# A change to a kernel

A Trainium2 kernel in raw Bass for eight cores. Each change is traced through the code before it is run; then its result is given, and at the end why.

## The reference

~~~python
import math
import jax, jax.numpy as jnp
from jax import lax
import numpy as np
D_MODEL = 2048
BATCH = 4
SEQ = 4096
DEPTH = 1
CHUNK = 64
Q_BLOCK = 128
EPS = 1e-6
NEG_INF = -1e30
ROPE_THETA = 10000.0
MLA_HEADS = 8
Q_LORA = 512
KV_LORA = 256
QK_NOPE = 128
QK_ROPE = 64
V_HEAD = 128
MLA_WIDTH = MLA_HEADS * V_HEAD
FOX_HEADS = 8
FOX_HEAD_DIM = 128
FOX_WIDTH = FOX_HEADS * FOX_HEAD_DIM
MIX_WIDTH = MLA_WIDTH + FOX_WIDTH
IN_SPLITS = (Q_LORA, KV_LORA, QK_ROPE, FOX_WIDTH, FOX_WIDTH, FOX_WIDTH, FOX_HEADS)
IN_DIM = sum(IN_SPLITS)
FFN_HIDDEN = ((8 * D_MODEL // 3 + 255) // 256) * 256
kernel_name = "hybrid_mla_fox_parallel_heads"
def rms_norm(x, g):
    xf = x.astype(jnp.float32)
    y = xf * lax.rsqrt(jnp.mean(xf * xf, axis=-1, keepdims=True) + EPS)
    return y.astype(x.dtype) * g
def apply_rope(x, cos, sin):
    half = x.shape[-1] // 2
    x1, x2 = x[..., :half], x[..., half:]
    return jnp.concatenate([x1 * cos - x2 * sin, x2 * cos + x1 * sin], axis=-1)
def block_attention(q, k, v, scale, causal_unit, log_decay=None):
    B, H, S, _ = q.shape
    dv = v.shape[-1]
    n_blocks = S // Q_BLOCK
    key_unit = jnp.arange(S) // causal_unit
    def one_block(i):
        start = i * Q_BLOCK
        q_i = lax.dynamic_slice_in_dim(q, start, Q_BLOCK, axis=2)
        t = start + jnp.arange(Q_BLOCK)
        s = jnp.einsum('bhqd,bhkd->bhqk', q_i, k).astype(jnp.float32) * scale
        if log_decay is not None:
            c_i = lax.dynamic_slice_in_dim(log_decay, start, Q_BLOCK, axis=2)
            s = s + c_i[..., :, None] - log_decay[..., None, :]
        allowed = key_unit[None, :] <= (t // causal_unit)[:, None]
        s = jnp.where(allowed, s, NEG_INF)
        p = jax.nn.softmax(s, axis=-1).astype(v.dtype)
        return jnp.einsum('bhqk,bhkd->bhqd', p, v)
    out = lax.map(one_block, jnp.arange(n_blocks))
    return out.transpose(1, 2, 0, 3, 4).reshape(B, H, S, dv)
def setup_inputs(seed: int = 0) -> dict:
    key = jax.random.key(seed)
    ks = jax.random.split(key, 20)
    def nrm(k, shape, fan_in):
        return jax.random.normal(k, shape, jnp.float32) * fan_in ** -0.5
    def gain(k, shape):
        return 1.0 + 0.02 * jax.random.normal(k, shape, jnp.float32)
    x = jax.random.normal(ks[0], (BATCH, SEQ, D_MODEL), jnp.float32)
    offset = jax.random.randint(ks[1], (BATCH,), 0, 4096, dtype=jnp.int32)
    positions = (jnp.arange(SEQ, dtype=jnp.int32)[None, :] + offset[:, None]).astype(jnp.int32)
    return {
        "x": x,
        "positions": positions,
        "g_attn_norm": gain(ks[2], (DEPTH, D_MODEL)),
        "w_in": nrm(ks[3], (DEPTH, D_MODEL, IN_DIM), D_MODEL),
        "b_forget": jax.random.uniform(ks[4], (DEPTH, FOX_HEADS), jnp.float32, 1.0, 4.0),
        "g_q_lat": gain(ks[5], (DEPTH, Q_LORA)),
        "w_uq": nrm(ks[6], (DEPTH, Q_LORA, MLA_HEADS * (QK_NOPE + QK_ROPE)), Q_LORA),
        "g_kv_lat": gain(ks[7], (DEPTH, KV_LORA)),
        "w_ukv": nrm(ks[8], (DEPTH, KV_LORA, MLA_HEADS * (QK_NOPE + V_HEAD)), KV_LORA),
        "g_out_mla": gain(ks[9], (DEPTH, MLA_WIDTH)),
        "g_out_fox": gain(ks[10], (DEPTH, FOX_WIDTH)),
        "w_out": nrm(ks[11], (DEPTH, MIX_WIDTH, D_MODEL), MIX_WIDTH),
        "g_ffn_norm": gain(ks[12], (DEPTH, D_MODEL)),
        "w_gate": nrm(ks[13], (DEPTH, D_MODEL, FFN_HIDDEN), D_MODEL),
        "w_up": nrm(ks[14], (DEPTH, D_MODEL, FFN_HIDDEN), D_MODEL),
        "w_down": nrm(ks[15], (DEPTH, FFN_HIDDEN, D_MODEL), FFN_HIDDEN),
        "g_final_norm": gain(ks[16], (D_MODEL,)),
    }
def reference(x, positions, g_attn_norm, w_in, b_forget, g_q_lat, w_uq, g_kv_lat,
              w_ukv, g_out_mla, g_out_fox, w_out, g_ffn_norm, w_gate, w_up, w_down,
              g_final_norm):
    B, S, _ = x.shape
    inv_freq = ROPE_THETA ** (-jnp.arange(0, QK_ROPE, 2, dtype=jnp.float32) / QK_ROPE)
    ang = positions.astype(jnp.float32)[..., None] * inv_freq
    cos = jnp.cos(ang)[:, :, None, :].astype(x.dtype)
    sin = jnp.sin(ang)[:, :, None, :].astype(x.dtype)
    split_idx = list(np.cumsum(IN_SPLITS)[:-1])
    for l in range(DEPTH):
        h = rms_norm(x, g_attn_norm[l])
        proj = h @ w_in[l]
        q_lat, kv_lat, k_rope, fq, fk, fv, f_logit = jnp.split(proj, split_idx, axis=-1)
        q = (rms_norm(q_lat, g_q_lat[l]) @ w_uq[l]).reshape(B, S, MLA_HEADS, QK_NOPE + QK_ROPE)
        q_nope, q_pe = q[..., :QK_NOPE], q[..., QK_NOPE:]
        q_pe = apply_rope(q_pe, cos, sin)
        kv = (rms_norm(kv_lat, g_kv_lat[l]) @ w_ukv[l]).reshape(B, S, MLA_HEADS, QK_NOPE + V_HEAD)
        k_nope, v_mla = kv[..., :QK_NOPE], kv[..., QK_NOPE:]
        k_pe = apply_rope(k_rope[:, :, None, :], cos, sin)
        k_pe = jnp.broadcast_to(k_pe, (B, S, MLA_HEADS, QK_ROPE))
        q_mla = jnp.concatenate([q_nope, q_pe], axis=-1).transpose(0, 2, 1, 3)
        k_mla = jnp.concatenate([k_nope, k_pe], axis=-1).transpose(0, 2, 1, 3)
        v_mla = v_mla.transpose(0, 2, 1, 3)
        o_mla = block_attention(q_mla, k_mla, v_mla, 1.0 / math.sqrt(QK_NOPE + QK_ROPE), CHUNK)
        o_mla = o_mla.transpose(0, 2, 1, 3).reshape(B, S, MLA_WIDTH)
        q_fox = fq.reshape(B, S, FOX_HEADS, FOX_HEAD_DIM).transpose(0, 2, 1, 3)
        k_fox = fk.reshape(B, S, FOX_HEADS, FOX_HEAD_DIM).transpose(0, 2, 1, 3)
        v_fox = fv.reshape(B, S, FOX_HEADS, FOX_HEAD_DIM).transpose(0, 2, 1, 3)
        log_f = jax.nn.log_sigmoid(f_logit.astype(jnp.float32) + b_forget[l].astype(jnp.float32))
        c = jnp.cumsum(log_f.transpose(0, 2, 1), axis=-1)
        o_fox = block_attention(q_fox, k_fox, v_fox, 1.0 / math.sqrt(FOX_HEAD_DIM), 1, c)
        o_fox = o_fox.transpose(0, 2, 1, 3).reshape(B, S, FOX_WIDTH)
        mixed = jnp.concatenate([rms_norm(o_mla, g_out_mla[l]), rms_norm(o_fox, g_out_fox[l])], axis=-1)
        x = x + mixed @ w_out[l]
        h2 = rms_norm(x, g_ffn_norm[l])
        x = x + (jax.nn.silu(h2 @ w_gate[l]) * (h2 @ w_up[l])) @ w_down[l]
    return rms_norm(x, g_final_norm)
~~~

## The kernel

This version passes the check below. Parts that the changes do not touch are left out, as marked.

~~~python
import contextlib
import math
import numpy as np
import concourse.bass as bass
import concourse.mybir as mybir
from concourse.bass_utils import run_bass_kernel_spmd
F32 = mybir.dt.float32
BF16 = mybir.dt.bfloat16
I32 = mybir.dt.int32
U8 = mybir.dt.uint8
AF = mybir.ActivationFunctionType
ALU = mybir.AluOpType
AX = mybir.AxisListType
D = 2048
S = 4096
NB = 32
NO = 16
FF = 5632
NCH = FF // 128
EPS = 1e-6
QSCALE = 1.0 / math.sqrt(192.0)
FSCALE = 1.0 / math.sqrt(128.0)
PI = float(np.pi)
NEG = -1.0e30
ARENA_BYTES = 211968
GROUPED = ("c", "ca", "c2", "c3", "cs", "cq0", "cq1", "pos", "rope", "cb", "cl0", "cl1", "cr0", "cr1", "x0a")
ENGS = ("pe", "act", "dve", "pool", "sp")
class Op:
    __slots__ = ("eng", "fn", "deps", "needed", "count", "dma_sem")
    def __init__(self, eng, fn, dma_sem):
        self.eng = eng
        self.fn = fn
        self.deps = []
        self.needed = False
        self.count = None
        self.dma_sem = dma_sem
def _base(k):
    return k[0] if isinstance(k, tuple) else k
class Prog:
    def __init__(self, nc):
        self.nc = nc
        self.ops = {e: [] for e in ENGS}
        self.state = {}
        self.inherit = {}
        self.touch = {}
        self.last_dma = {}
    def op(self, eng, fn, reads=(), writes=(), dma_sem=None):
        o = Op(eng, fn, dma_sem)
        deps = []
# ... lines 50 to 88 left out
    def emit(self):
# ... lines 90 to 97 left out
        with contextlib.ExitStack() as st:
            sems = {n: st.enter_context(nc.semaphore(n)) for n in all_names}
# ... lines 100 to 138 left out
_DTSZ = {F32: 4, BF16: 2, I32: 4, U8: 1}
class Arena:
    def __init__(self, P, arena_ap):
        self.P = P
        self.a = arena_ap
        self.top = 0
        self.live = []
        self.dead = []
        self.uid = 0
        self.peak = 0
        self.cap = ARENA_BYTES
    def alloc(self, name, shape, dt, parts=128):
        self.uid += 1
        name = "%s#%d" % (name, self.uid)
        n = 1
        for s in shape:
            n *= s
        size = (n * _DTSZ[dt] + 63) // 64 * 64
        off = self.top
        self.top += size
        self.peak = max(self.peak, self.top)
        assert self.top <= self.cap, ("SBUF arena overflow", name, self.top)
        inh = []
        for (nm, o, s) in self.dead:
            if o < off + size and off < o + s:
                inh.extend(self.P.touch.get(nm, {}).values())
        self.P.inherit[name] = inh
        self.live.append((name, off, size))
        v = self.a[0:parts, off:off + n * _DTSZ[dt]].bitcast(dt)
        if len(shape) == 2:
            v = v.rearrange("p (a b) -> p a b", a=shape[0])
        elif len(shape) == 3:
            v = v.rearrange("p (a b c) -> p a b c", a=shape[0], b=shape[1])
        return name, v
    def at(self, name, shape, dt, off):
        self.uid += 1
        name = "%s#%d" % (name, self.uid)
        n = 1
        for s in shape:
            n *= s
        size = n * _DTSZ[dt]
        assert off % 64 == 0 and off + size <= ARENA_BYTES, (name, off, size)
        inh = []
        for (nm, o, s) in self.dead + self.live:
            if o < off + size and off < o + s:
                inh.extend(self.P.touch.get(nm, {}).values())
        self.P.inherit[name] = inh
        self.dead.append((name, off, size))
        v = self.a[:, off:off + size].bitcast(dt)
        if len(shape) == 2:
            v = v.rearrange("p (a b) -> p a b", a=shape[0])
        elif len(shape) == 3:
            v = v.rearrange("p (a b c) -> p a b c", a=shape[0], b=shape[1])
        return name, v
    def mark(self):
        return (self.top, len(self.live))
    def release(self, mark):
        top, nl = mark
        self.dead.extend(self.live[nl:])
        del self.live[nl:]
        self.top = top
def build_program():
    nc = bass.Bass("TRN2", target_bir_lowering=False)
    def din(name, shape, dt=F32):
        return nc.dram_tensor(name, list(shape), dt, kind="ExternalInput").ap()
    xT = din("xT", [8, 128, 16, 512])
    x_own = din("x_own", [S // 2, D])
    pos_d = din("pos", [S], I32)
    w_vf = din("w_vf", [3, 128, 16, 344])
    w_kl = din("w_kl", [128, 16, 384])
    w_ql = din("w_ql", [128, 16, 512])
# ... lines 210 to 233 left out
    out_d = nc.dram_tensor("out", [S // 2, D], F32, kind="ExternalOutput").ap()
    def scratch(name, shape, dt=BF16):
        return nc.dram_tensor(name, list(shape), dt, kind="Internal").ap()
    KTM = scratch("s_ktm", [8, 128, S])
    KTF = scratch("s_ktf", [8, 128, S])
    VM = scratch("s_vm", [S, 1024])
    VF = scratch("s_vf", [S, 1024])
    QTN = scratch("s_qtn", [8, 128, S // 2])
    QTP = scratch("s_qtp", [8, 64, S // 2])
    QTF = scratch("s_qtf", [8, 128, S // 2])
    OTS = scratch("s_ots", [16, 128, S // 2])
    KPE = scratch("s_kpe", [64, S])
    ROPE = scratch("s_rope", [3, 32, S], F32)
    CB = scratch("s_cb", [3, 8, NB, 128])
    KVN = scratch("s_kvn", [8, 128, 2, 512])
    QNT = scratch("s_qnt", [4, 128, 4, 512])
    X1S = scratch("s_x1", [NO, 128, D], F32)
    H2S = scratch("s_h2", [8, 128, 16, 128])
    with contextlib.ExitStack() as es:
        arena_t = es.enter_context(nc.sbuf_tensor("arena", [128, ARENA_BYTES], U8))
        ps_all = es.enter_context(nc.psum_tensor("bank", [128, 4096], F32))[:]
        banks = [ps_all[:, i * 512:(i + 1) * 512] for i in range(8)]
        P = Prog(nc)
        A = Arena(P, arena_t[:])
        BK = [("ps", i) for i in range(8)]
        def bf_bank(i):
            return banks[i][:].bitcast(BF16).rearrange("p (a b) -> p a b", a=8)
        def dma(q, out, in_, reads, writes, sem):
            return P.op(q, lambda e: e.dma_start(out=out, in_=in_), reads=reads, writes=writes, dma_sem=sem)
        def mm(out, lhsT, rhs, start, stop, reads, writes):
            return P.op("pe", lambda e: e.matmul(out, lhsT=lhsT, rhs=rhs, start=start, stop=stop), reads=reads, writes=writes)
        def tr(out, in_, reads, writes):
            return P.op("pe", lambda e: e.transpose(out=out, in_=in_, identity=identb), reads=list(reads) + [k_identb], writes=writes)
        def act(out, in_, func, reads, writes, bias=None, scale=None, accum=None):
            kw = {}
            if bias is not None:
                kw["bias"] = bias
            if scale is not None:
                kw["scale"] = scale
            if accum is not None:
                kw["accum_out"] = accum
            return P.op("act", lambda e: e.activation(out=out, in_=in_, func=func, **kw), reads=reads, writes=writes)
        def amul(out, in_, c, reads, writes):
            return P.op("act", lambda e: e.mul(out=out, in_=in_, mul=c), reads=reads, writes=writes)
        def tcopy(eng, out, in_, reads, writes):
            if eng == "act":
                return P.op("act", lambda e: e.copy(out=out, in_=in_), reads=reads, writes=writes)
            return P.op(eng, lambda e: e.tensor_copy(out=out, in_=in_), reads=reads, writes=writes)
        def tt(eng, out, in0, in1, op, reads, writes):
            return P.op(eng, lambda e: e.tensor_tensor(out=out, in0=in0, in1=in1, op=op), reads=reads, writes=writes)
        def ts(eng, out, in0, s1, s2, op0, op1, reads, writes):
            if s2 is None:
                return P.op(eng, lambda e: e.tensor_scalar(out=out, in0=in0, scalar1=s1, scalar2=None, op0=op0), reads=reads, writes=writes)
            return P.op(eng, lambda e: e.tensor_scalar(out=out, in0=in0, scalar1=s1, scalar2=s2, op0=op0, op1=op1), reads=reads, writes=writes)
        def stt(eng, out, in0, scalar, in1, op0, op1, reads, writes):
            return P.op(eng, lambda e: e.scalar_tensor_tensor(out=out, in0=in0, scalar=scalar, in1=in1, op0=op0, op1=op1), reads=reads, writes=writes)
        def memset(eng, ap, val, writes):
            return P.op(eng, lambda e: e.memset(ap, val), writes=writes)
        def finish():
            P.emit()
            build_program.peak = A.peak
            return nc
# ... lines 296 to 299 left out
        k_hpib, hpib = A.alloc("hpib", [1], F32)
# ... lines 301 to 308 left out
        def rsqrt_mean(ssq_ap, k_ssq, n_feat, out_ap, k_out, width):
            o = cnt_sm[0] % 2
            cnt_sm[0] += 1
            lnv = lnv_all[:, o * 32:o * 32 + width]
            act(lnv, ssq_ap, AF.Ln, [k_ssq, k_epsb], [(k_lnv, o)], bias=epsb, scale=1.0 / n_feat)
            act(out_ap, lnv, AF.Exp, [(k_lnv, o)], [k_out], scale=-0.5)
# ... lines 315 to 318 left out
        k_if, invf = A.alloc("invf", [1], F32)
        k_dlt, dlt = A.alloc("dlt", [2, NO], F32)
        k_gat, gat = A.alloc("gat", [16], F32)
        k_gq, gq = A.alloc("gq", [4], F32)
        k_gkv, gkv = A.alloc("gkv", [2], F32)
# ... lines 324 to 326 left out
        dma("act", dlt, dlt_d.rearrange("p (a n) -> p a n", a=2), [], [k_dlt], "ca")
        dma("act", gq, g_q, [], [k_gq], "ca")
        dma("act", gkv, g_kv, [], [k_gkv], "ca")
        memset("dve", onesb, 1.0, [k_onesb])
        NT = 8
# ... lines 332 to 335 left out
        wvf = wvf.rearrange("p a (k c) -> p a k c", k=16)
        k_wql, wql = A.alloc("wql", [16, 512], BF16)
        off_ql = A.live[-1][1]
        k_wfq, wfq = A.alloc("wfq", [8, 16, 128], BF16)
# ... lines 340 to 351 left out
        k_kst, kst = A.alloc("kst", [4, 512], BF16)
        k_lst, lst = A.alloc("lst", [4, 512], BF16)
        k_fac, fac = A.alloc("fac", [512], F32)
        k_pst, pst = A.alloc("pst", [512], F32)
        k_cs, cs = A.alloc("cs", [512], F32)
        off_fac = A.live[-3][1]
        def rope_tables():
            tb0 = off_fq
            k_pi, pos_i = A.at("pos_i", [1024], I32, tb0)
            k_pf, pos_f = A.at("pos_f", [1024], F32, tb0 + 4096)
            k_t1, t1 = A.at("t1", [1024], F32, tb0 + 8192)
            k_kk, kk_ = A.at("kk", [1024], F32, tb0 + 12288)
            k_cos, cosT = A.at("cosT", [1024], F32, tb0 + 16384)
            k_sin, sinT = A.at("sinT", [1024], F32, tb0 + 20480)
            for q in range(4):
                dma("act", pos_i[q * 32:(q + 1) * 32, :], pos_d[q * 1024:(q + 1) * 1024].partition_broadcast(32), [], [(k_pi, q)], "pos")
            MAGIC = 12582912.0
            C1 = 6.28125
            C2 = 2 * PI - 6.28125
            tcopy("dve", pos_f, pos_i, [(k_pi, q) for q in range(4)], [k_pf])
            ts("dve", pos_f, pos_f, invf, None, ALU.mult, None, [k_pf, k_if], [k_pf])
            ts("dve", t1, pos_f, 1.0 / (2 * PI), MAGIC, ALU.mult, ALU.add, [k_pf], [k_t1])
            ts("dve", kk_, t1, -MAGIC, None, ALU.add, None, [k_t1], [k_kk])
            stt("dve", t1, kk_, -C1, pos_f, ALU.mult, ALU.add, [k_kk, k_pf], [k_t1])
            stt("dve", pos_f, kk_, -C2, t1, ALU.mult, ALU.add, [k_kk, k_t1], [k_pf])
            ts("dve", pos_f, pos_f, -3.1415925, 3.1415925, ALU.max, ALU.min, [k_pf], [k_pf])
            stt("dve", t1, pos_f, -1.0, pos_f, ALU.mult, ALU.max, [k_pf], [k_t1])
            act(cosT, t1, AF.Sin, [k_t1, k_hpib], [k_cos], bias=hpib, scale=-1.0)
            ts("dve", kk_, t1, -PI / 2, None, ALU.add, None, [k_t1], [k_kk])
            stt("dve", t1, kk_, -1.0, kk_, ALU.mult, ALU.max, [k_kk], [k_t1])
            act(sinT, t1, AF.Sin, [k_t1, k_hpib], [k_sin], bias=hpib, scale=-1.0)
            act(kk_, pos_f, AF.Sign, [k_pf], [k_kk])
            tt("dve", sinT, sinT, kk_, ALU.mult, [k_sin, k_kk], [k_sin])
            ts("dve", t1, sinT, -1.0, None, ALU.mult, None, [k_sin], [k_t1])
            for ri, (tl, kt) in enumerate(((cosT, k_cos), (sinT, k_sin), (t1, k_t1))):
                for q in range(4):
                    dma("act", ROPE[ri][:, q * 1024:(q + 1) * 1024], tl[q * 32:(q + 1) * 32, :], [kt], [("ROPE", ri, q)], "rope")
        rope_keys = [("ROPE", ri, q) for ri in range(3) for q in range(4)]
        xst = []
        for c in range(4):
            xst.append(A.at("xst%d" % c, [4, 512], F32, off_fq + 8192 * c))
        for c in range(2):
            xst.append((("xs", c), xs[:, c]))
# ... lines 395 to 398 left out
        def x0_load(t):
            for c in range(4):
                k_, t_ = xst[4 * t + c]
                dma("pool", t_, xT[t][:, c * 4:(c + 1) * 4], [], [k_], "xst%d" % (4 * t + c))
# ... lines 403 to 411 left out
        bkc_ = [0]
        held = set()
        def nbank():
            while bkc_[0] % 7 in held:
                bkc_[0] += 1
            b = bkc_[0] % 7
            bkc_[0] += 1
            return b
        def slot_of(t):
            return t if t < 2 else (t - 1) % 2
        def xbuf(t, c):
            if t < 2:
                return xst[4 * t + c]
            r = c % 2
            return (k_xs, r), xs[:, r]
        def prep_load(t, c):
            k_, t_ = xbuf(t, c)
            dma("sp", t_, xT[t][:, c * 4:(c + 1) * 4], [], [k_], "xs%d" % (c % 2))
        def prep_vec(t, c):
            r = c % 2
            s = slot_of(t)
            kx, xv = xbuf(t, c)
            for kk in range(4):
                k = c * 4 + kk
                ts("dve", hT[:, s, k], xv[:, kk], gat[:, k:k + 1], None, ALU.mult, None, [kx, k_gat], [(k_hT, s, k)])
            xf = xv.rearrange("p a b -> p (a b)")
            act(xf, xf, AF.Square, [kx], [kx])
            x2 = xv.rearrange("p (a b) c -> p a b c", a=2)
            tt("dve", x2[:, 0], x2[:, 0], x2[:, 1], ALU.add, [kx], [kx])
            tt("dve", sq[:, r, 0], xv[:, 0], xv[:, 1], ALU.add, [kx], [(k_sq, r)])
        def prep_pe(t, c):
            r = c % 2
            s = slot_of(t)
            mm(banks[7], onesb, sq[:, r, 0], c == 0, c == 3, [k_onesb, (k_sq, r)], [BK[7]])
            if c == 3:
                act(rbc[:, s], banks[7], AF.Ln, [BK[7], k_epsb], [(k_rbc, s)], bias=epsb, scale=1.0 / D)
                act(rbc[:, s], rbc[:, s], AF.Exp, [(k_rbc, s)], [(k_rbc, s)], scale=-0.5)
        def prep_nat(t):
            s = slot_of(t)
            b = nbank()
            for blk in range(4):
                mm(banks[b][:, blk:blk + 1], rbc[:, s, blk * 128:(blk + 1) * 128], identf[:, 0:1], True, True, [(k_rbc, s), k_identf], [BK[b]])
            tcopy("dve", rnat[:, s], banks[b][:, 0:4], [BK[b]], [(k_rnat, s)])
        def hk(s):
            return [(k_hT, s, k) for k in range(16)]
        sqc = [0]
        def lat_mm(t, w, kws, nch):
            s = slot_of(t)
            bs = []
            for ch in range(nch):
                b = nbank()
                bs.append(b)
                if ch < nch - (nch % 2):
                    held.add(b)
                for k in range(16):
                    mm(banks[b][:, 0:512], w[:, k, ch * 128:(ch + 1) * 128], hT[:, s, k], k == 0, k == 15, [(k_hT, s, k), kws(k)], [BK[b]])
            return bs
        k_zq, zq = k_lst, lst
        def lat_sq(bs):
            for i, b in enumerate(bs):
                act(zq[:, i], banks[b][:, 0:512], AF.Square, [BK[b]], [(k_zq, i)])
        def lat_norm(t, bs, g, k_g, feats, dst, dtag):
            s = slot_of(t)
            nb = len(bs)
            b = nbank()
            for i in range(nb):
                mm(banks[b][:, 0:512], onesb, zq[:, i], i == 0, i == nb - 1, [k_onesb, (k_zq, i)], [BK[b]])
            tt("dve", fac, banks[b][:, 0:512], rbc[:, s], ALU.mult, [BK[b], (k_rbc, s)], [k_fac])
            tt("dve", fac, fac, rbc[:, s], ALU.mult, [k_fac, (k_rbc, s)], [k_fac])
            act(fac, fac, AF.Ln, [k_fac, k_epsb], [k_fac], bias=epsb, scale=1.0 / feats)
            act(fac, fac, AF.Exp, [k_fac], [k_fac], scale=-0.5)
            tt("dve", fac, fac, rbc[:, s], ALU.mult, [k_fac, (k_rbc, s)], [k_fac])
            for i in range(nb):
                stt("dve", lst[:, i], banks[bs[i]][:, 0:512], g[:, i:i + 1], fac, ALU.mult, ALU.mult, [BK[bs[i]], k_g, k_fac], [(k_lst, i)])
            dma("sp", dst, lst[:, 0:nb], [(k_lst, i) for i in range(nb)], [dtag], "lst")
        kc_ = [0]
        def kslot():
            r = kc_[0] % 4
            kc_[0] += 1
            return r
        def u_kl(t):
            cs_load(t)
            bs = lat_mm(t, wkl, lambda k: (k_wkl, k // 4), 3)
            return u_kl2(t, bs)
        def cs_load(t):
            for i, ri in enumerate((0, 0, 2, 1)):
                dma("sp", cs[i * 32:(i + 1) * 32, :], ROPE[ri][:, t * 512:(t + 1) * 512], rope_keys, [(k_cs, i)], "cs")
        def u_kl2(t, bs):
            s = slot_of(t)
            lat_sq(bs[0:2])
            b = bs[2]
            tt("dve", pst[0:64], banks[b][0:64, 0:512], cs[0:64], ALU.mult, [BK[b], (k_cs, 0), (k_cs, 1)], [k_pst])
            tt("dve", fac[0:64], banks[b][64:128, 0:512], cs[64:128], ALU.mult, [BK[b], (k_cs, 2), (k_cs, 3)], [k_fac])
            tt("dve", pst[0:64], pst[0:64], fac[0:64], ALU.add, [k_pst, k_fac], [k_pst])
            r = kslot()
            tt("dve", kst[0:64, r], pst[0:64], rbc[0:64, s], ALU.mult, [k_pst, (k_rbc, s)], [(k_kst, r)])
            dma("sp", KPE[:, t * 512:(t + 1) * 512], kst[0:64, r], [(k_kst, r)], [("KPE", t)], "kst%d" % r)
            return bs
        def u_kln(t, bs):
            lat_norm(t, bs[0:2], gkv, k_gkv, 256, KVN[t], ("KVN", t))
        def u_ql(t):
            bs = lat_mm(t, wql, lambda k: k_wql, 4)
            lat_sq(bs)
            return bs
        def u_qln(t, bs):
            lat_norm(t, bs, gq, k_gq, 512, QNT[t // 2], ("QNT", t // 2))
        vc_ = [0]
        def u_V(t, blk, j):
            s = slot_of(t)
            n = t * 4 + blk
            b = nbank()
            for k in range(16):
                mm(banks[b][:, 0:344], hT[:, s, k, blk * 128:(blk + 1) * 128], wvf[:, j, k], k == 0, k == 15, [(k_hT, s, k), (k_wvf, j)], [BK[b]])
            v = vc_[0] % 4
            vc_[0] += 1
            rs = rnat[:, s, blk:blk + 1]
            w = 344 if j < 2 else 336
            if j == 1:
                ts("dve", vst[:, v, 0:w], banks[b][:, 0:w], rs, None, ALU.mult, None, [BK[b], (k_rnat, s)], [(k_vst, v)])
            else:
                act(vst[:, v, 0:w], banks[b][:, 0:w], AF.Identity, [BK[b], (k_rnat, s)], [(k_vst, v)], scale=rs)
            if j == 2:
                ts("dve", flog[:, n, :], banks[b][:, 336:344], rs, None, ALU.mult, None, [BK[b], (k_rnat, s)], [(k_flog, n)])
            dma("sp", VF[n * 128:(n + 1) * 128, j * 344:j * 344 + w], vst[:, v, 0:w], [(k_vst, v)], [("VF", n, j)], "vst%d" % v)
        def u_K(t, h):
            s = slot_of(t)
            b = nbank()
            for k in range(16):
                mm(banks[b][:, 0:512], wfk[:, h, k], hT[:, s, k], k == 0, k == 15, [(k_hT, s, k), (k_wfk, h)], [BK[b]])
            r = kslot()
            tt("dve", kst[:, r], banks[b][:, 0:512], rbc[:, s], ALU.mult, [BK[b], (k_rbc, s)], [(k_kst, r)])
            dma("sp", KTF[h][:, t * 512:(t + 1) * 512], kst[:, r], [(k_kst, r)], [("KTF", h, t)], "kst%d" % r)
        def u_Q(t, h):
            s = slot_of(t)
            g = t // 2
            b = nbank()
            for k in range(16):
                mm(banks[b][:, 0:512], wfq[:, h, k], hT[:, s, k], k == 0, k == 15, [(k_hT, s, k), (k_wfq, h)], [BK[b]])
            r = kslot()
            stt("dve", kst[:, r], banks[b][:, 0:512], FSCALE, rbc[:, s], ALU.mult, ALU.mult, [BK[b], (k_rbc, s)], [(k_kst, r)])
            dma("sp", QTF[h][:, g * 512:(g + 1) * 512], kst[:, r], [(k_kst, r)], [("QTF", h, g)], "kst%d" % r)
        def kq_units(t):
            st = {}
            u = [lambda: st.__setitem__("kl", u_kl(t)), lambda: u_K(t, 0), lambda: u_kln(t, st["kl"])]
            u += [lambda: u_K(t, 1), lambda: (u_K(t, 2), held.clear())]
            u += [lambda h=h: u_K(t, h) for h in range(3, 8)]
            return u
        def own_units(t):
            st = {}
            u = [lambda: st.__setitem__("ql", u_ql(t)), lambda: u_Q(t, 0), lambda: u_qln(t, st["ql"])]
            u += [lambda: u_Q(t, 1), lambda: (u_Q(t, 2), held.clear())]
            u += [lambda h=h: u_Q(t, h) for h in range(3, 8)]
            return u
        def tile_units(t):
            u = [lambda b=b, j=j: u_V(t, b, j) for b in range(4) for j in range(3)]
            return u + kq_units(t) + (own_units(t) if t % 2 == 0 else [])
        def prep_units(t):
            def both(*fs):
                return lambda: [f(*a) for f, a in fs]
            return [both((prep_load, (t, 0)), (prep_load, (t, 1))),
                    both((prep_vec, (t, 0)), (prep_load, (t, 2))),
                    both((prep_vec, (t, 1)), (prep_load, (t, 3)), (prep_pe, (t, 0))),
                    both((prep_vec, (t, 2)), (prep_pe, (t, 1))),
                    both((prep_vec, (t, 3)), (prep_pe, (t, 2))),
                    both((prep_pe, (t, 3)),),
                    both((prep_nat, (t,)),)]
        def weave(main, side):
            n, m = len(main), len(side)
            j = 0
            for i, f in enumerate(main):
                while j < m and j * n <= i * m:
                    side[j]()
                    j += 1
                f()
            while j < m:
                side[j]()
                j += 1
        def prep_first(t):
            for c in range(4):
                prep_vec(t, c)
                prep_pe(t, c)
            prep_nat(t)
        prep_first(0)
        for b in range(4):
            u_V(0, b, 0)
        prep_first(1)
        rope_tables()
        k_wql, wql = A.at("wql2", [16, 512], BF16, off_ql)
        k_wfq, wfq = A.at("wfq2", [8, 16, 128], BF16, off_fq)
        dma("pool", wql, w_ql, [], [k_wql], "wql")
        for h in range(8):
            dma("pool", wfq[:, h], w_fq[h], [], [(k_wfq, h)], "wfq%d" % h)
        for b in range(4):
            u_V(1, b, 0)
        for j in range(1, 3):
            for t in range(2):
                for b in range(4):
                    u_V(t, b, j)
        for f in kq_units(0):
            f()
        for f in kq_units(1):
            f()
        weave(own_units(0), prep_units(2))
        for t in range(2, NT - 1):
            weave(tile_units(t), prep_units(t + 1))
        lu = tile_units(NT - 1)
        for f in lu[:16]:
            f()
        o_ = off_xs
        k_trif, trif = A.at("trif", [128], F32, o_)
        k_onesf, onesf = A.at("onesf", [128], F32, o_ + 512)
        dma("pool", trif, tri_d, [], [k_trif], "c2")
        dma("pool", onesf, ones_d, [], [k_onesf], "c2")
# ... lines 625 to 644 left out
        for t in range(NT):
            dma("pool", kvn[:, t], KVN[t], [("KVN", t)], [(k_kvn, t)], "wfq%d" % t)
        for g in range(4):
            dma("pool", qnt[:, g], QNT[g], [("QNT", g)], [(k_qnt, g)], "qnt%d" % g)
        for sl in range(2):
            memset("dve", Vb[sl][:, :, 128:130], 1.0, [(kV[sl], "ones")])
# ... lines 651 to 677 left out
        def own_v(ap):
            return ap.rearrange("p (g o i) h -> p g o i h", g=4, o=2)[:, :, 0]
        def oth_v(ap):
            return ap.rearrange("p (g o i) h -> p g o i h", g=4, o=2)[:, :, 1]
        def g4(ap):
            return ap.rearrange("p (g i) h -> p g i h", g=4)
        def c_chain1():
            lflat = lpos.rearrange("p n h -> p (n h)")
            bt, bo = nbank(), nbank()
            mm(banks[bt][:, 0:256], trif, lflat, True, True, [k_trif, k_l], [BK[bt]])
            mm(banks[bo][:, 0:256], onesf, lflat, True, True, [k_onesf, k_l], [BK[bo]])
            tcopy("dve", tbc.rearrange("p n h -> p (n h)"), banks[bo][:, 0:256], [BK[bo]], [k_tb])
            tcopy("dve", negc.rearrange("p n h -> p (n h)"), banks[bt][:, 0:256], [BK[bt]], [k_negc])
            tt("dve", g4(psum_), own_v(tbc), oth_v(tbc), ALU.add, [k_tb], [k_ps])
            memset("dve", Sx[:, 0, :], 0.0, [(k_Sx, 0)])
            for a in range(1, NO):
                tt("dve", Sx[:, a, :], Sx[:, a - 1, :], psum_[:, a - 1, :], ALU.add, [(k_Sx, a - 1), k_ps], [(k_Sx, a)])
            sxk = [(k_Sx, a) for a in range(NO)]
            for o, view, oview in ((0, own_v, oth_v), (1, oth_v, own_v)):
                dv = g4(dlt[:, o, :].unsqueeze(2).broadcast_to([128, NO, 8]))
                tt("dve", view(pre), oview(tbc), dv, ALU.mult, [k_tb, k_dlt], [(k_pre, o)])
                tt("dve", view(pre), view(pre), g4(Sx), ALU.add, [(k_pre, o)] + sxk, [(k_pre, o)])
            tt("dve", negc, negc, pre, ALU.add, [k_negc, (k_pre, 0), (k_pre, 1)], [k_negc])
            for g in range(4):
                tt("dve", biasg[:, g], negc, Sx[:, 4 * g:4 * g + 1, :].broadcast_to([128, NB, 8]), ALU.subtract, [k_negc] + sxk, [(k_bg, g)])
                tt("dve", dg[:, :, 8 * g:8 * g + 8], negc[:, 8 * g:8 * g + 8, :].rearrange("p i h -> p h i"),
                   Sx[:, 4 * g:4 * g + 1, :].broadcast_to([128, 8, 8]).rearrange("p i h -> p h i"), ALU.subtract, [k_negc] + sxk, [(k_dg, g)])
            act(wrel.rearrange("p (g i) h -> p g h i", g=4), dg.rearrange("p h (g o i) -> p g h o i", g=4, o=2)[:, :, :, 0], AF.Exp, [(k_dg, g) for g in range(4)], [k_wr], scale=-1.0)
        def c_chain2():
            for j in range(2):
                b = nbank()
                P.op("pe", lambda e, b=b, j=j: e.transpose(out=banks[b][:, 0:128], in_=dg[:, 4 * j:4 * j + 4].rearrange("p h n -> p (h n)"), identity=identf),
                     reads=[(k_dg, g) for g in range(4)] + [k_identf], writes=[BK[b]])
                tcopy("dve", dgT[:, j], banks[b][:, 0:128], [BK[b]], [(k_dgT, j)])
            dk = [(k_dgT, 0), (k_dgT, 1)]
            tcopy("dve", dp[:, 0], dgT, dk, [(k_dp, 0)])
            tt("dve", dr, dgT, dp[:, 0], ALU.subtract, dk + [(k_dp, 0)], [k_dr])
            tcopy("dve", dp[:, 1], dr, [k_dr], [(k_dp, 1)])
            tt("dve", dr, dr, dp[:, 1], ALU.subtract, [k_dr, (k_dp, 1)], [k_dr])
            tcopy("dve", dp[:, 2], dr, [k_dr], [(k_dp, 2)])
            for part in range(3):
                for j in range(2):
                    dma("sp", CB[part][4 * j:4 * j + 4].rearrange("h n t -> (h n) t"), dp[:, part, j], [(k_dp, part)], [("CB", part, j)], "cb")
        c_chain1()
        for f in lu[16:]:
            f()
        c_chain2()
        o_ = off_fk
        k_cl, cl = A.at("cl", [2, S], BF16, o_)
        k_Q1, QT1 = A.at("QT1", [S // 2], BF16, o_ + 16384)
        k_QP, QP = A.at("QP", [2, S // 2], BF16, o_ + 20480)
# ... lines 729 to 745 left out
        QTs = ((k_Q0, QT0), (k_Q1, QT1))
        dma("sp", gout, g_out.partition_broadcast(128), [], [k_gout], "c12")
        memset("dve", kpeT[64:128, :], 0.0, [(k_kpeT, "z")])
        VM_v = VM.rearrange("(n p) c -> p n c", p=128)
        VF_v = VF.rearrange("(n p) c -> p n c", p=128)
        HORD = list(range(8, 16)) + list(range(8))
# ... lines 752 to 793 left out
        def fbank():
            return 3
        QTP_f = QTP.rearrange("h d t -> (h d) t")
        s2c = [0]
        def sslot():
            r = s2c[0] % 4
            s2c[0] += 1
            return r
        def m_qtab(g):
            t = 2 * g
            k_cq, cq = kcq[g % 2], cqb[g % 2]
            for j, rows in enumerate(((0, 0, 0, 0), (2, 1, 2, 1))):
                for i, ri in enumerate(rows):
                    dma("sp", cq[i * 32:(i + 1) * 32, j], ROPE[ri][:, t * 512:(t + 1) * 512], rope_keys, [(k_cq, j, i)], "cq%d" % (g % 2))
# ... lines 808 to 819 left out
        def m_qn(g, h):
            b = fbank()
            for k in range(4):
                mm(banks[b][:, 0:512], wuqn[:, k, h * 128:(h + 1) * 128], qnt[:, g, k], k == 0, k == 3, [k_wuqn, (k_qnt, g)], [BK[b]])
            r = sslot()
            ts("dve", stg[:, r], banks[b][:, 0:512], QSCALE, None, ALU.mult, None, [BK[b]], [(k_stg, r)])
            dma("sp", QTN[h][:, g * 512:(g + 1) * 512], stg[:, r], [(k_stg, r)], [("QTN", h, g)], "stg%d" % r)
        def m_kn(t, h):
            b = fbank()
            for k in range(2):
                mm(banks[b][:, 0:512], wkn[:, k, h * 128:(h + 1) * 128], kvn[:, t, k], k == 0, k == 1, [k_wkn, (k_kvn, t)], [BK[b]])
            r = sslot()
            tcopy("dve", stg[:, r], banks[b][:, 0:512], [BK[b]], [(k_stg, r)])
            dma("sp", KTM[h][:, t * 512:(t + 1) * 512], stg[:, r], [(k_stg, r)], [("KTM", h, t)], "stg%d" % r)
        def m_v(t, blk, hf):
            n = t * 4 + blk
            v = vs2c[0] % 4
            vs2c[0] += 1
            b = fbank()
            for k in range(2):
                mm(banks[b][:, 0:512], kvn[:, t, k, blk * 128:(blk + 1) * 128], wkv[:, k, hf * 512:(hf + 1) * 512], k == 0, k == 1, [k_wkv, (k_kvn, t)], [BK[b]])
            tcopy("dve", vs2[:, v], banks[b][:, 0:512], [BK[b]], [(k_vs2, v)])
            dma("sp", VM[n * 128:(n + 1) * 128, hf * 512:(hf + 1) * 512], vs2[:, v], [(k_vs2, v)], [("VM", n, hf)], "vs2%d" % v)
# ... lines 843 to 859 left out
        def blk_n(m, ty):
            return (m // 4) * 8 + ty * 4 + m % 4
# ... lines 862 to 929 left out
        def bks(u):
            return [BK[u["slot"] + j] for j in range(len(u["tys"]))]
        def pks(u):
            return [(k_PT, u["pslot"] + j) for j in range(len(u["tys"]))]
        def t_qk(u):
# ... lines 935 to 937 left out
            W = 512 - 128 * u["i"]
# ... lines 939 to 949 left out
        def t_sm(u):
            fox = u["hh"] >= 8
            h = u["hh"] % 8
            W = 512 - 128 * u["i"]
# ... lines 954 to 966 left out
        def nop():
            pass
# ... lines 969 to 1000 left out
            def f1():
                P.op("dve", lambda e, o=rcb[:, gs].unsqueeze(2), i_=osb[:, gs, :, 128:129]: e.reciprocal(out=o, in_=i_), reads=ok, writes=[(k_rcb, gs)])
                tt("dve", of3, osb[:, gs, :, 0:128], rcb[:, gs].unsqueeze(2).broadcast_to([128, 4, 128]), ALU.mult, ok + [(k_rcb, gs)], [k_of])
            def f2():
                tt("dve", obf[:, gs], of3, gout[:, hh * 128:(hh + 1) * 128].unsqueeze(1).broadcast_to([128, 4, 128]), ALU.mult, [k_of, k_gout], [(k_obf, gs)])
            def f3():
                tt("dve", osq, of32, of32, ALU.mult, [k_of], [k_sq2])
            def f4():
                P.op("dve", lambda e, o=ssq_att[:, 4 * g:4 * g + 4, hh]: e.tensor_reduce(out=o, in_=os3, axis=AX.X, op=ALU.add),
                     reads=[k_sq2], writes=[(k_ssa, g, hh)])
            def do_tr():
                for j in range(2):
                    b = ob + j
                    tv = banks[b][:, 320:448].bitcast(BF16).rearrange("p (a d) -> p a d", a=2)
                    for q in range(2):
                        tr(tv[:, q, :], obf[:, gs, 2 * j + q], [(k_obf, gs)], [BK[b]])
                    tcopy("dve", OTh[:, sl, g * 512 + j * 256:g * 512 + (j + 1) * 256], tv.rearrange("p a d -> p (a d)"), [BK[b]], [(k_OTh, sl, g, j)])
                dma("sp", OTS[hh][:, g * 512:(g + 1) * 512], OTh[:, sl, g * 512:(g + 1) * 512], [(k_OTh, sl, g, 0), (k_OTh, sl, g, 1)], [("OTS", hh, g)], "OTh%d_%d" % (sl, g))
# ... lines 1019 to 1024 left out
        def pe_cost(u):
            W = 512 - 128 * u["i"]
            c = 0
            for ty in u["tys"]:
                c += (W / 2.4 + 3) * (1 if u["hh"] >= 8 and not u["dia"] else 2) + (W // 128) * 57
            return c
        def act_cost(u):
            W = 512 - 128 * u["i"]
            return (260 if u["hh"] >= 8 and not u["dia"] else 170) + 0.85 * W * len(u["tys"])
# ... lines 1034 to 1036 left out
        GORD = (3, 0, 2, 1)
# ... lines 1038 to 1052 left out
        def x_load(bi):
            a = GORD[bi // 4] * 4 + bi % 4
            r = bi % 3
            dma("sp", xr[r], x_own[a * 128:(a + 1) * 128, :], [], [(k_xr[r], ct) for ct in range(4)], "xr%d" % r)
        def ot_load(gi):
            g = GORD[gi]
            sl = gi % 2
            if gi < 2:
                k_, t_ = A.at("OTg%d" % sl, [16, 512], BF16, off_kl + 57344 + sl * 20608)
                k_OTg.append(k_)
                OTg.append(t_)
            for i in range(2):
                dma("pool", OTg[sl][:, i * 8:(i + 1) * 8, :], OTS_v[:, i * 8:(i + 1) * 8, g * 512:(g + 1) * 512],
                    [("OTS", c, g) for c in range(i * 8, (i + 1) * 8)], [(k_OTg[sl], i)], "OTg%d_%d" % (sl, i))
        gcount = [0]
        fi, credit, flast = 0, 0.0, -2
        U = len(units)
# ... lines 1070 to 1120 left out
        NG = NCH // 4
        def gu_load(c):
            for j, wv in enumerate((w_gate, w_up)):
                sl = 2 * (c % 3) + j
                cc = c % NCH
                dma("pool", wgu[sl], wv[cc], [], [k_w[sl]], "wgu%d" % sl)
# ... lines 1127 to 1142 left out
        def norm2(bi):
            r, s_ = bi % 3, bi % 2
            xk = [(k_xr[r], ct) for ct in range(4)]
            dma("sp", X1S[bi], xr[r], xk, [("X1S", bi)], "x1s%d" % r)
            act(hn2[:, s_], xr[r], AF.Square, xk, [(k_hn2, s_), (k_ss2, bi)], accum=ss2[:, bi:bi + 1])
            rsqrt_mean(ss2[:, bi:bi + 1], (k_ss2, bi), D, rs2[:, bi:bi + 1], (k_rs2, bi), 1)
            stt("dve", hn2[:, s_], xr[r], rs2[:, bi:bi + 1], gffn, ALU.mult, ALU.mult, xk + [(k_rs2, bi), k_gffn, (k_hn2, s_)], [(k_hn2, s_)])
            if bi + 3 < NO:
                x_load(bi + 3)
# ... lines 1152 to 1190 left out
        def wd_load(c):
            cc = c % NCH
            dma("pool", wd[:, c % 8, :], w_down[cc * 128:(cc + 1) * 128, :], [], [(k_wd, c % 8)], "wd%d" % (c % 8))
# ... lines 1194 to 1205 left out
        def down(cs_, i):
            for ct in range(4):
                bk = ((6, 7) + ((0, 1), (2, 3), (4, 5))[ucnt[0] % 3])[dcnt[0] % 4]
                dcnt[0] += 1
                for ci, c in enumerate(cs_):
                    ga = (c // 4) % 2
                    mm(banks[bk], aT[:, ga, c % 4, i * 128:(i + 1) * 128], wd[:, c % 8, ct * 512:(ct + 1) * 512], ci == 0, ci == len(cs_) - 1,
                       [(k_aT, ga, c % 4, i // 4), (k_wd, c % 8)], [BK[bk]])
                xs_ = x1[:, i, ct * 512:(ct + 1) * 512]
                tt("dve", xs_, banks[bk], xs_, ALU.add, [BK[bk], (k_x1, i, ct)], [(k_x1, i, ct)])
        def final(tg, i):
            bi = tg * 8 + i
            xk = [(k_x1, i, ct) for ct in range(4)]
            act(sq5, x1[:, i, :], AF.Square, xk, [k_sq5, (k_ss3, bi)], accum=ss3[:, bi:bi + 1])
            rsqrt_mean(ss3[:, bi:bi + 1], (k_ss3, bi), D, rs3[:, bi:bi + 1], (k_rs3, bi), 1)
        def final2(tg, i):
            bi = tg * 8 + i
            a = GORD[bi // 4] * 4 + bi % 4
            xk = [(k_x1, i, ct) for ct in range(4)]
            stt("dve", x1[:, i, :], x1[:, i, :], rs3[:, bi:bi + 1], gfin, ALU.mult, ALU.mult, xk + [(k_rs3, bi), k_gfin], xk)
            dma("sp", out_d[a * 128:(a + 1) * 128, :], x1[:, i, :], xk, [("out", a)], "xo%d" % i)
        def x1_load(tg, after=()):
            for i in range(8):
                dma("sp", x1[:, i, :], X1S[tg * 8 + i], [("X1S", tg * 8 + i)] + list(after), [(k_x1, i, ct) for ct in range(4)], "xo%d" % i)
# ... lines 1230 to 1259 left out
def own_blocks(par):
    r = []
    for j in range(8):
        r += [4 * j, 4 * j + 3] if par == 0 else [4 * j + 1, 4 * j + 2]
    return r
def key_order(par):
    ow, ot = own_blocks(par), own_blocks(1 - par)
    r = []
    for g in range(4):
        r += ow[4 * g:4 * g + 4] + ot[4 * g:4 * g + 4]
    return r
# ... lines 1271 to 1285 left out
    invf = (10000.0 ** (-np.arange(0, 64, 2, dtype=np.float32) / 64)).astype(np.float32)
# ... lines 1287 to 1295 left out
_NC_CACHE = {}
def _kmaj(w):
    k = w.shape[0] // 128
    return np.ascontiguousarray(w.reshape(k, 128, w.shape[1]).transpose(1, 0, 2))
def _heads(w):
    return np.ascontiguousarray(w.reshape(16, 128, 8, 128).transpose(2, 1, 0, 3))
def _chunks(w):
    return np.ascontiguousarray(w.reshape(16, 128, NCH, 128).transpose(2, 1, 0, 3))
# ... lines 1304 to 1351 left out
~~~

## The check

Each version is built for the chip and then run in the instruction-level simulator with its race detector on. The run must end, and the outputs must be finite and agree with the reference within bounds. A version can fail by a data race, a semaphore race, a deadlock, NaN or inf, wrong values, a read of memory that it has not written, or a refusal by the build. The simulator fills memory that was never written with NaN and refuses most reads of bytes that still belong to an earlier tile.

## Change 1, to the kernel above

~~~diff
--- before.py
+++ after.py
@@ -355,7 +355,7 @@
         k_pst, pst = A.alloc("pst", [512], F32)
         k_cs, cs = A.alloc("cs", [512], F32)
         off_fac = A.live[-3][1]
-        def rope_tables():
+        def rope_stages():
             tb0 = off_fq
             k_pi, pos_i = A.at("pos_i", [1024], I32, tb0)
             k_pf, pos_f = A.at("pos_f", [1024], F32, tb0 + 4096)
@@ -364,28 +364,34 @@
             k_cos, cosT = A.at("cosT", [1024], F32, tb0 + 16384)
             k_sin, sinT = A.at("sinT", [1024], F32, tb0 + 20480)
             for q in range(4):
-                dma("act", pos_i[q * 32:(q + 1) * 32, :], pos_d[q * 1024:(q + 1) * 1024].partition_broadcast(32), [], [(k_pi, q)], "pos")
+                dma("sp", pos_i[q * 32:(q + 1) * 32, :], pos_d[q * 1024:(q + 1) * 1024].partition_broadcast(32), [], [(k_pi, q)], "pos")
             MAGIC = 12582912.0
             C1 = 6.28125
             C2 = 2 * PI - 6.28125
-            tcopy("dve", pos_f, pos_i, [(k_pi, q) for q in range(4)], [k_pf])
-            ts("dve", pos_f, pos_f, invf, None, ALU.mult, None, [k_pf, k_if], [k_pf])
-            ts("dve", t1, pos_f, 1.0 / (2 * PI), MAGIC, ALU.mult, ALU.add, [k_pf], [k_t1])
-            ts("dve", kk_, t1, -MAGIC, None, ALU.add, None, [k_t1], [k_kk])
-            stt("dve", t1, kk_, -C1, pos_f, ALU.mult, ALU.add, [k_kk, k_pf], [k_t1])
-            stt("dve", pos_f, kk_, -C2, t1, ALU.mult, ALU.add, [k_kk, k_t1], [k_pf])
-            ts("dve", pos_f, pos_f, -3.1415925, 3.1415925, ALU.max, ALU.min, [k_pf], [k_pf])
-            stt("dve", t1, pos_f, -1.0, pos_f, ALU.mult, ALU.max, [k_pf], [k_t1])
-            act(cosT, t1, AF.Sin, [k_t1, k_hpib], [k_cos], bias=hpib, scale=-1.0)
-            ts("dve", kk_, t1, -PI / 2, None, ALU.add, None, [k_t1], [k_kk])
-            stt("dve", t1, kk_, -1.0, kk_, ALU.mult, ALU.max, [k_kk], [k_t1])
-            act(sinT, t1, AF.Sin, [k_t1, k_hpib], [k_sin], bias=hpib, scale=-1.0)
-            act(kk_, pos_f, AF.Sign, [k_pf], [k_kk])
-            tt("dve", sinT, sinT, kk_, ALU.mult, [k_sin, k_kk], [k_sin])
-            ts("dve", t1, sinT, -1.0, None, ALU.mult, None, [k_sin], [k_t1])
-            for ri, (tl, kt) in enumerate(((cosT, k_cos), (sinT, k_sin), (t1, k_t1))):
-                for q in range(4):
-                    dma("act", ROPE[ri][:, q * 1024:(q + 1) * 1024], tl[q * 32:(q + 1) * 32, :], [kt], [("ROPE", ri, q)], "rope")
+            def r0():
+                tcopy("dve", pos_f, pos_i, [(k_pi, q) for q in range(4)], [k_pf])
+                ts("dve", pos_f, pos_f, invf, None, ALU.mult, None, [k_pf, k_if], [k_pf])
+                ts("dve", t1, pos_f, 1.0 / (2 * PI), MAGIC, ALU.mult, ALU.add, [k_pf], [k_t1])
+                ts("dve", kk_, t1, -MAGIC, None, ALU.add, None, [k_t1], [k_kk])
+            def r1():
+                stt("dve", t1, kk_, -C1, pos_f, ALU.mult, ALU.add, [k_kk, k_pf], [k_t1])
+                stt("dve", pos_f, kk_, -C2, t1, ALU.mult, ALU.add, [k_kk, k_t1], [k_pf])
+                ts("dve", pos_f, pos_f, -3.1415925, 3.1415925, ALU.max, ALU.min, [k_pf], [k_pf])
+                stt("dve", t1, pos_f, -1.0, pos_f, ALU.mult, ALU.max, [k_pf], [k_t1])
+            def r2():
+                act(cosT, t1, AF.Sin, [k_t1, k_hpib], [k_cos], bias=hpib, scale=-1.0)
+                ts("dve", kk_, t1, -PI / 2, None, ALU.add, None, [k_t1], [k_kk])
+                stt("dve", t1, kk_, -1.0, kk_, ALU.mult, ALU.max, [k_kk], [k_t1])
+            def r3():
+                act(sinT, t1, AF.Sin, [k_t1, k_hpib], [k_sin], bias=hpib, scale=-1.0)
+                act(kk_, pos_f, AF.Sign, [k_pf], [k_kk])
+            def r4():
+                tt("dve", sinT, sinT, kk_, ALU.mult, [k_sin, k_kk], [k_sin])
+                ts("dve", t1, sinT, -1.0, None, ALU.mult, None, [k_sin], [k_t1])
+                for ri, (tl, kt) in enumerate(((cosT, k_cos), (sinT, k_sin), (t1, k_t1))):
+                    for q in range(4):
+                        dma("sp", ROPE[ri][:, q * 1024:(q + 1) * 1024], tl[q * 32:(q + 1) * 32, :], [kt], [("ROPE", ri, q)], "rope")
+            return [r0, r1, r2, r3, r4]
         rope_keys = [("ROPE", ri, q) for ri in range(3) for q in range(4)]
         xst = []
         for c in range(4):
@@ -436,6 +442,9 @@
                 ts("dve", hT[:, s, k], xv[:, kk], gat[:, k:k + 1], None, ALU.mult, None, [kx, k_gat], [(k_hT, s, k)])
             xf = xv.rearrange("p a b -> p (a b)")
             act(xf, xf, AF.Square, [kx], [kx])
+        def prep_add(t, c):
+            r = c % 2
+            kx, xv = xbuf(t, c)
             x2 = xv.rearrange("p (a b) c -> p a b c", a=2)
             tt("dve", x2[:, 0], x2[:, 0], x2[:, 1], ALU.add, [kx], [kx])
             tt("dve", sq[:, r, 0], xv[:, 0], xv[:, 1], ALU.add, [kx], [(k_sq, r)])
@@ -470,7 +479,7 @@
         def lat_sq(bs):
             for i, b in enumerate(bs):
                 act(zq[:, i], banks[b][:, 0:512], AF.Square, [BK[b]], [(k_zq, i)])
-        def lat_norm(t, bs, g, k_g, feats, dst, dtag):
+        def lat_norm_a(t, bs, feats):
             s = slot_of(t)
             nb = len(bs)
             b = nbank()
@@ -480,6 +489,9 @@
             tt("dve", fac, fac, rbc[:, s], ALU.mult, [k_fac, (k_rbc, s)], [k_fac])
             act(fac, fac, AF.Ln, [k_fac, k_epsb], [k_fac], bias=epsb, scale=1.0 / feats)
             act(fac, fac, AF.Exp, [k_fac], [k_fac], scale=-0.5)
+        def lat_norm_b(t, bs, g, k_g, dst, dtag):
+            s = slot_of(t)
+            nb = len(bs)
             tt("dve", fac, fac, rbc[:, s], ALU.mult, [k_fac, (k_rbc, s)], [k_fac])
             for i in range(nb):
                 stt("dve", lst[:, i], banks[bs[i]][:, 0:512], g[:, i:i + 1], fac, ALU.mult, ALU.mult, [BK[bs[i]], k_g, k_fac], [(k_lst, i)])
@@ -508,13 +520,17 @@
             dma("sp", KPE[:, t * 512:(t + 1) * 512], kst[0:64, r], [(k_kst, r)], [("KPE", t)], "kst%d" % r)
             return bs
         def u_kln(t, bs):
-            lat_norm(t, bs[0:2], gkv, k_gkv, 256, KVN[t], ("KVN", t))
+            lat_norm_a(t, bs[0:2], 256)
+        def u_klm(t, bs):
+            lat_norm_b(t, bs[0:2], gkv, k_gkv, KVN[t], ("KVN", t))
         def u_ql(t):
             bs = lat_mm(t, wql, lambda k: k_wql, 4)
             lat_sq(bs)
             return bs
         def u_qln(t, bs):
-            lat_norm(t, bs, gq, k_gq, 512, QNT[t // 2], ("QNT", t // 2))
+            lat_norm_a(t, bs, 512)
+        def u_qlm(t, bs):
+            lat_norm_b(t, bs, gq, k_gq, QNT[t // 2], ("QNT", t // 2))
         vc_ = [0]
         def u_V(t, blk, j):
             s = slot_of(t)
@@ -553,14 +569,14 @@
         def kq_units(t):
             st = {}
             u = [lambda: st.__setitem__("kl", u_kl(t)), lambda: u_K(t, 0), lambda: u_kln(t, st["kl"])]
-            u += [lambda: u_K(t, 1), lambda: (u_K(t, 2), held.clear())]
-            u += [lambda h=h: u_K(t, h) for h in range(3, 8)]
+            u += [lambda: u_K(t, 1), lambda: u_klm(t, st["kl"]), lambda: u_K(t, 2), lambda: (u_K(t, 3), held.clear())]
+            u += [lambda h=h: u_K(t, h) for h in range(4, 8)]
             return u
         def own_units(t):
             st = {}
             u = [lambda: st.__setitem__("ql", u_ql(t)), lambda: u_Q(t, 0), lambda: u_qln(t, st["ql"])]
-            u += [lambda: u_Q(t, 1), lambda: (u_Q(t, 2), held.clear())]
-            u += [lambda h=h: u_Q(t, h) for h in range(3, 8)]
+            u += [lambda: u_Q(t, 1), lambda: u_qlm(t, st["ql"]), lambda: u_Q(t, 2), lambda: (u_Q(t, 3), held.clear())]
+            u += [lambda h=h: u_Q(t, h) for h in range(4, 8)]
             return u
         def tile_units(t):
             u = [lambda b=b, j=j: u_V(t, b, j) for b in range(4) for j in range(3)]
@@ -569,10 +585,12 @@
             def both(*fs):
                 return lambda: [f(*a) for f, a in fs]
             return [both((prep_load, (t, 0)), (prep_load, (t, 1))),
-                    both((prep_vec, (t, 0)), (prep_load, (t, 2))),
-                    both((prep_vec, (t, 1)), (prep_load, (t, 3)), (prep_pe, (t, 0))),
+                    both((prep_vec, (t, 0)),),
+                    both((prep_add, (t, 0)), (prep_vec, (t, 1)), (prep_load, (t, 2))),
+                    both((prep_add, (t, 1)), (prep_load, (t, 3)), (prep_pe, (t, 0))),
                     both((prep_vec, (t, 2)), (prep_pe, (t, 1))),
-                    both((prep_vec, (t, 3)), (prep_pe, (t, 2))),
+                    both((prep_add, (t, 2)), (prep_vec, (t, 3))),
+                    both((prep_add, (t, 3)), (prep_pe, (t, 2))),
                     both((prep_pe, (t, 3)),),
                     both((prep_nat, (t,)),)]
         def weave(main, side):
@@ -589,24 +607,24 @@
         def prep_first(t):
             for c in range(4):
                 prep_vec(t, c)
+                prep_add(t, c)
                 prep_pe(t, c)
             prep_nat(t)
         prep_first(0)
         for b in range(4):
             u_V(0, b, 0)
         prep_first(1)
-        rope_tables()
+        rst = rope_stages()
         k_wql, wql = A.at("wql2", [16, 512], BF16, off_ql)
+        dma("pool", wql, w_ql, [], [k_wql], "wql")
+        vlist = [(1, b, 0) for b in range(4)] + [(t, b, j) for j in range(1, 3) for t in range(2) for b in range(4)]
+        for vi, (t, b, j) in enumerate(vlist):
+            u_V(t, b, j)
+            if vi % 3 == 2 and rst:
+                rst.pop(0)()
         k_wfq, wfq = A.at("wfq2", [8, 16, 128], BF16, off_fq)
-        dma("pool", wql, w_ql, [], [k_wql], "wql")
         for h in range(8):
             dma("pool", wfq[:, h], w_fq[h], [], [(k_wfq, h)], "wfq%d" % h)
-        for b in range(4):
-            u_V(1, b, 0)
-        for j in range(1, 3):
-            for t in range(2):
-                for b in range(4):
-                    u_V(t, b, j)
         for f in kq_units(0):
             f()
         for f in kq_units(1):
~~~

### Trace

1. The hunks, in order.
 - `rope_tables` becomes `rope_stages`: five closures r0 to r4 over pos_i, pos_f, t1, kk, cosT and sinT at off_fq. The "pos" and "rope" DMAs move from act to sp.
 - `prep_vec` loses its two adds to `prep_add` (xs, sq).
 - `lat_norm` splits into `lat_norm_a` (bank, fac) and `lat_norm_b` (fac, lst, the store to KVN or QNT).
 - `u_klm` and `u_qlm` are added.
 - `kq_units` and `own_units` each gain a unit at index 4, and `held.clear()` moves to the K3 or Q3 unit.
 - `prep_units` grows from 7 to 9 entries, with loads 2 and 3 later.
 - `prep_first` calls `prep_add`.
 - The driver interleaves the rope stages with V units, and the wfq2 allocation moves below them.

2. Rope stages. `vlist` has 4 + 16 = 20 entries. `vi % 3 == 2` holds at vi = 2, 5, 8, 11, 14 and 17, and the list holds five stages, so r0 to r4 run at 2, 5, 8, 11 and 14; at 17 `and rst` is false. Is any stage left out before its ROPE readers? `cs_load` first runs in `kq_units(0)`, after the whole loop, and reads `rope_keys`, all 12 of which r4 writes. All five stages precede it.

3. Could wfq2 overwrite the rope tables? `A.at("wfq2", ...)` is now called after the loop. Its inherit list takes the touches of every overlapping dead name, so it includes the ROPE stores that read cosT, sinT and t1. The rope tables are themselves allocated after `prep_first(1)`, so they inherit the xst reads. wql2 lies at off_ql and keeps its place directly after `prep_first(1)`. Had wfq2 stayed above the loop, later rope touches would have escaped it; the move avoids that.

4. Within the stages, t1 is read by the cosT `act` in r2 and rewritten by the second `stt` of r2; kk_ is written by DVE in r2 and by ACT in r3, after the `stt` that reads it. All pass through `P.op` with k_t1 and k_kk, in the same sequence as before. sp now carries the pos loads and ROPE stores, all traced after their producers, so that queue gains no wait on a later instruction. The bodies of `op` and `emit` are left out; what GROUPED does exactly is not guessed.

5. prep_units for tile t. Unit 0 loads chunks 0 and 1 into xs slots 0 and 1. Unit 1 runs vec0. Unit 2 runs add0, vec1, then load2 into slot 0, after add0's last read of it. Unit 3 runs add1, load3 into slot 1, and pe0. Unit 4: vec2, pe1. Unit 5: add2, vec3. Unit 6: add3, pe2. Units 7 and 8: pe3, then nat. sq slot 0 therefore sees add0, pe0, add2, pe2; slot 1 sees add1, pe1, add3, pe3. The bank 7 chain starts at c = 0 and stops at c = 3, and `nbank` yields only banks 0 to 6. No slot is refilled early.

6. Does the longer hold starve `nbank`? `u_ql` holds 4 of 7 banks (nch 4) and `u_kl` holds 2. Three or five remain for Q0, the norm bank, Q1, Q2, Q3 and nat. Release now follows `u_qlm`, the last reader of the held banks. The rotation always finds a bank.

7. fac and zq/lst across the split. Between `u_kln` and `u_klm` the unit list has only `u_K(t, 1)`, which writes kst, and woven prep units touch xs, hT, sq, rbc and rnat. rbc for tile t is in `slot_of(t)`, and for t at least 2 tile t + 1 uses the other slot. fac survives within a list that runs without a break.

8. One list is broken: `lu = tile_units(NT - 1)`, then `for f in lu[:16]`, and `for f in lu[16:]` much later. Neither slice is in the diff. For t = 7, odd, the list is 12 V units plus kq_units. Before: index 12 kl, 13 K0, 14 kln (with the whole norm and the KVN[7] store), 15 K1, 16 K2. After: 12 kl, 13 K0, 14 kln (`lat_norm_a` only), 15 K1, 16 `u_klm`. The first slice now ends one unit before the store.

9. What lies between the slices and uses KVN[7]? The printed lines are `for t in range(NT):` with `dma("pool", kvn[:, t], KVN[t], [("KVN", t)], [(k_kvn, t)], "wfq%d" % t)`, traced before `c_chain1()` and before `lu[16:]`. At t = 7 the load reads key ("KVN", 7). The only writer of that key is `lat_norm_b` through `dma("sp", dst, lst[:, 0:nb], ..., [dtag], "lst")`, called by `u_klm(7)`, and no instance of it has been traced yet. For t = 0 to 6 the complete lists have already run, so those loads are sound.

10. Could dependency tracking still hold the load back? `P.op` is called in trace order, and an operation can only depend on ones already created; no earlier writer of ("KVN", 7) exists. The later store would instead see the load as an earlier reader and be placed after it. The load therefore fetches Internal DRAM scratch that nothing has filled, and the pair is more likely ordered the wrong way than unordered.

11. Where do those bytes go? `kvn[:, 7]` feeds `m_kn(7, h)` as rhs and `m_v(7, blk, hf)` as lhsT. The products go to KTM[h][:, 3584:4096] and VM rows 3584 to 4095. Every contraction uses all 128 partitions of both k chunks, so every MLA key and value of the last tile would be computed from those bytes. Nothing reloads kvn[:, 7] in the printed lines.

12. A second place: `c_chain1` and buffers from the left-out lines 625 to 644 now stand between the two norm halves. If any of them lies at off_fac, its writes would meet the later fac reads. Those offsets are not printed, so this remains open. qnt is safe: `own_units` for t = 6 finished within its weave, so QNT[3] is stored.

13. Weighing. The rope, prep, sq and bank changes close. The certain fault is the unchanged cut at 16, which leaves `u_klm(7)` after the load of KVN[7]. On every schedule the load takes unwritten scratch, which the simulator fills with NaN. A report naming the unwritten read itself is the close alternative; a race over fac is only possible. The forecast is a failure by NaN.

Verdict before the run: it produces NaN or inf (chance of passing: 4 in 100).

### Result

The version produced NaN or inf.

~~~text
NonfiniteError: s_kvn has 131072 nan elements, 100%
~~~

## Trying a fix

Steps 8 to 10 found this fault: the 131072 NaN elements of s_kvn match one [128, 2, 512] slab, KVN[7], loaded before its store. The unchanged cut at 16 must move to 17 in both slices, so that `u_klm(7)` is traced before the load.

~~~diff
--- before.py
+++ after.py
@@ -634,5 +634,5 @@
             weave(tile_units(t), prep_units(t + 1))
         lu = tile_units(NT - 1)
-        for f in lu[:16]:
+        for f in lu[:17]:
             f()
         o_ = off_xs
@@ -738,5 +738,5 @@
                     dma("sp", CB[part][4 * j:4 * j + 4].rearrange("h n t -> (h n) t"), dp[:, part, j], [(k_dp, part)], [("CB", part, j)], "cb")
         c_chain1()
-        for f in lu[16:]:
+        for f in lu[17:]:
             f()
         c_chain2()
~~~

With 17 units, the first slice ends with `u_klm(7)`, so the kvn load finds the store of ("KVN", 7) as its writer, and fac and lst are finished before later buffers are placed. The second slice again starts at K2, as in the passing kernel. Two banks stay held until K3, leaving five for `c_chain1`. A hidden fault in the rope stages or in the sp queue under the left-out `emit` is the remaining risk, and it looks small. Chance of passing: 92 in 100.

The patched version passed the check.

The run confirms that a cut at 17 removes the failure; the patched version was not run on a chip. The patch cures the fault and keeps the split norm. It gives up only the placing of `u_klm(7)` behind the cut. "must move to 17" is too strong: with `u_klm` placed before `u_K(t, 1)` in `kq_units`, the cut at 16 would also take it in, at less distance from `lat_norm_a`.

## Why change 1 failed

The rule comes from the code: a load must be traced after the store that fills its source. Before the change, the unit `u_kln` made the whole norm and its store at index 14, inside the first slice, which protected the load. A chip would be harmed as well, since the traced order loads before the store and leaves stale bytes in the keys and values of the last tile (not run).

The trace in hindsight. The forecast was right, by the real cause. Steps 8 to 10 decided it. Step 3 has one false phrase: wql2 "keeps its place directly after `prep_first(1)`"; `rst = rope_stages()` stands between them. Step 4 also miscounts: r2 has only one `stt`, the one that rewrites t1, after a `ts`; its point about the order stands. The path to KTM and VM in step 11 was not reached, since the message names only `s_kvn`. Step 12 rested on left-out lines; in the patched version `u_klm` is traced before `c_chain1`, so that doubt over fac is gone there. Step 4 left GROUPED open because `op` and `emit` are left out; the pass shows no failure from it in the simulator.

To carry over. When one unit of a work list is split in two, search for every slice of that list with a literal index, and check which unit now falls on each side and whether a load between the slices needs it.
